# A change to a kernel

A Trainium2 kernel in raw Bass. Each change is traced through the code before it is run; then its result is given, and at the end why.

## The inputs

From the reference program:

~~~python
D_MODEL = 1024
BATCH = 1
SEQ = 256
DEPTH = 2
N_MEM = 256
HEAD_DIM = 64
MIX_WIDTH = 3 * D_MODEL // 4
MIX_HEADS = MIX_WIDTH // HEAD_DIM
MEM_HEADS = 4
MEM_WIDTH = MEM_HEADS * HEAD_DIM
NSA_KV_GROUPS = 4
NSA_GROUP_SIZE = MIX_HEADS // NSA_KV_GROUPS
KV_WIDTH = NSA_KV_GROUPS * HEAD_DIM
CMP_BLOCK = 32
CMP_STRIDE = 16
CMP_HIDDEN = 2 * HEAD_DIM
SEL_BLOCK = 64
SEL_TOPN = 16
WINDOW = 512
NSA_Q_BLOCK = 64
FORCE_SCORE = 1.0e4
NSA_IN = MIX_WIDTH + 6 * KV_WIDTH + 3 * MIX_HEADS + MEM_WIDTH
DECAY_LORA = 64
ICLR_LORA = 64
GATE_LORA = 160
RW_SHIFT = 3 * MIX_WIDTH + DECAY_LORA + ICLR_LORA + GATE_LORA
RW_IN = RW_SHIFT + MEM_WIDTH
GN_EPS = 64e-5
FFN_HIDDEN = -(-8 * D_MODEL // (3 * 256)) * 256
N_NSA = (DEPTH + 1) // 2
N_RWKV = DEPTH // 2
RMS_EPS = 1e-6
NEG_INF = -1e30
DEPTH_2 = 1
CHUNK = 128
N_SGU_GROUPS = 8
SGU_WIDTH = D_MODEL
SGU_GROUP_DIM = SGU_WIDTH // N_SGU_GROUPS
N_HEADS = 8
HEAD_DIM_2 = 128
ATTN_WIDTH = N_HEADS * HEAD_DIM_2
Q_BLOCK = 128
def setup_inputs(seed=0):
    out = dict(first_inputs(seed))
    for name, value in second_inputs(seed + 1).items():
        if name != "x":
            out[name + "_2"] = value
    return out
def setup_inputs(seed=0):
    import zlib
    import numpy as np
    out = dict(_drawn_inputs(seed))
    spreads = {}
    factors = {'norm_mem': 7.099,
     'rw_w2': 50.981,
     'rw_k_k': 24.576,
     'rw_lnx_b': 14.573,
     'nsa_gate_b': 3.416,
     'rw_a2': 3.084,
     'rw_k_a': 6.412,
     'rw_lnx_w': 7.101}
    for name, (base, spread) in spreads.items():
        noise = np.random.default_rng([zlib.crc32(name.encode()), seed]).standard_normal(out[name].shape)
        drawn = base * np.exp(spread * noise) if base else spread * noise
        out[name] = __import__('jax').numpy.asarray(drawn.astype(out[name].dtype))
    for name, factor in factors.items():
        out[name] = (out[name] * factor).astype(out[name].dtype)
    return out
~~~

## The kernel

This version passes the check below. Parts that the changes do not touch are left out, as marked.

~~~python
import math
from contextlib import ExitStack
import numpy as np
import concourse.bass as bass
from concourse import mybir
F32 = mybir.dt.float32
F32R = mybir.dt.float32r
ALU = mybir.AluOpType
ACT = mybir.ActivationFunctionType
AX = mybir.AxisListType
P = 128
D = 1024
S = 256
QT = S // P
# ... lines 15 to 20 left out
FFN = 2816
FT = FFN // P
# ... lines 23 to 26 left out
EPS = 1e-6
# ... lines 28 to 32 left out
RING = 3
SPLITS = 2
PIECES = 2
SLOT = 2048
# ... lines 37 to 65 left out
    for qt in range(QT):
# ... lines 67 to 75 left out
    for qt in range(QT):
# ... lines 77 to 103 left out
def build(nc, T, out, ctx):
# ... lines 105 to 107 left out
    def sem(name):
        if name not in sems:
            sems[name] = ctx.enter_context(nc.semaphore(name))
        return sems[name]
    CAT, cst_np = shape_constants()
    base = (nc.sbuf_base + 63) // 64 * 64
# ... lines 114 to 122 left out
    ring = place("ring", RING * SLOT)
# ... lines 124 to 149 left out
    W_HI, W_LO = 0, SPLITS * SLOT
    w_hi = place("w_hi", SPLITS * SLOT, W_HI, F32R)
# ... lines 152 to 156 left out
    x_tm = x_res.rearrange("p (q c) -> p q c", q=QT)
    tm = rows_tm.rearrange("p (q c) -> p q c", q=QT)
# ... lines 159 to 222 left out
    ssq = tiny(2 * 10).rearrange("p (r q) -> p r q", q=QT)
    rms = tiny(2 * 10).rearrange("p (r q) -> p r q", q=QT)
# ... lines 225 to 229 left out
    half_sum = tiny(4).rearrange("p (q a) -> p q a", q=QT)
    mem_fm = tuple(tiles(place(f"mem_{part}", KT * S, MEM + m * KT * S, F32R)) for m, part in enumerate(("hi", "lo")))
# ... lines 232 to 239 left out
    def sc(pr, us):
        if isinstance(us, int):
            us = slice(us, us + 1)
        part, first = (sc_parts[pr][0], 0) if us.start < 8 else (sc_parts[pr][1], 8)
# ... lines 244 to 284 left out
    gains = take(4 * D).rearrange("p (g c) -> p g c", g=4)
    GAIN = {"final_norm": 0, "sgu_norm_g_2": 1, "mix_post_g_2": 2, "ffn_post_g_2": 3}
    u_g = take(QT * D).rearrange("p (q c) -> p q c", q=QT)
# ... lines 288 to 306 left out
    bank = [ctx.enter_context(nc.psum_tensor(f"bank{i}", [P, 512], F32)) for i in range(8)]
# ... lines 308 to 364 left out
    for qt in range(QT):
# ... lines 366 to 497 left out
    assert [name for name, _ in slots].index("wo1_3") % SPLITS == EARLY_SLOT
    SCALES = ["f0", "z", "f1", "b", "f2"]
    ROW_PRODUCTS = ["wo0_3", "f0_out10", "wo1_2", "f1_out10", "wo2_3", "f2_out10"]
    slot_no = {name: n for n, (name, _) in enumerate(slots)}
    landed, total = {}, [0] * RING
# ... lines 503 to 505 left out
        landed[name] = (n % RING, total[n % RING])
    split_names = [name for name, _ in slots]
    split_no = {name: m for m, name in enumerate(split_names)}
# ... lines 509 to 515 left out
    def pieces(name):
        w = width[name] // PIECES
        return [(i * w, (i + 1) * w) for i in range(PIECES)]
    unit_done = sem("unit_done")
    slot_landed = [sem(f"slot_landed{r}") for r in range(RING)]
    bank_free = [sem(f"bank_free{b}") for b in range(8)]
    def bank_of(name, i=0):
        return bank[uses[name][i][0]]
    def filled(name):
        return unit_done, number[name] + 1
    def evacuated(name, i=0):
        b, before = uses[name][i]
# ... lines 528 to 530 left out
    def tick(own, name=None):
        name = name or own["step"]
        own["counts"][name] = own["counts"].get(name, 0) + 1
        own["last"] = (sem(name), own["counts"][name])
        return sem(name)
    def freed(own, name, i=0):
        b, before = uses[name][i]
        own["last"] = (bank_free[b], before + 1)
        return bank_free[b]
    def last(own):
        return own["last"]
# ... lines 542 to 590 left out
    def _(sp):
        sp.dma_start(x_tm, T["x"][0].rearrange("(q p) c -> p q c", p=P)).then_inc(sem("x_in"), 16)
        sp.wait_ge(sem("vec_zero"), 1)
        for dst, src in vec_loads[1::2]:
            sp.dma_start(dst, src).then_inc(sem("vec_in"), 16)
        for n, (name, loads) in enumerate(slots):
            if n >= RING:
                sp.wait_ge(sem("lo_ready"), PIECES * (n - RING + 1))
            if name == "f0_in4":
                sp.wait_ge(*filled("f0_in0"))
# ... lines 601 to 604 left out
            if name == "f1_in4":
                sp.wait_ge(unit_done, number["f1_in0"] + 1)
                for gn, g in GAIN.items():
                    src = T[gn].rearrange("(a c) -> a c", a=1) if gn == "final_norm" else T[gn]
                    sp.dma_start(gains[:, g, :], src.to_broadcast((P, D))).then_inc(sem("gains_in"), 16)
                sp.dma_start(ws_raw, T["w_spatial_2"][0].rearrange("g t s -> t g s")).then_inc(sem("ws_in"), 16)
            r = n % RING
            for dst, src in loads(ring[:, r * SLOT:(r + 1) * SLOT]):
                sp.dma_start(dst, src).then_inc(slot_landed[r], 16)
# ... lines 614 to 616 left out
            if name == "ks":
                sp.wait_ge(sem("fm_full"), 4)
                sp.dma_start(tm, T["mem"][0].rearrange("(q p) c -> p q c", p=P)).then_inc(sem("mem_in"), 16)
        for i in range(4):
            sp.wait_ge(sem("post_added"), 5 + i)
            qt, half = divmod(i, 2)
            c = slice(half * 512, (half + 1) * 512)
            sp.dma_start(out[0].rearrange("(q p) c -> p q c", p=P)[:, qt, c], tm[:, qt, c]).then_inc(sem("y_out"), 16)
        sp.wait_ge(sem("y_out"), 64)
    @block.gpsimd
    def _(pool):
        own = counter("pool_step")
# ... lines 629 to 633 left out
        for pr in PR:
            pool.wait_ge(*evacuated(f"sc{pr}_2_1"))
            for li, s in enumerate(MERGES):
                for gi in range(3):
                    n = len(MERGES) * pr + li
                    if n >= 2:
                        pool.wait_ge(*filled(f"e{(n - 2) // len(MERGES)}_{MERGES[(n - 2) % len(MERGES)]}_{gi}"))
# ... lines 641 to 644 left out
    def _(pe):
# ... lines 646 to 652 left out
        def piece(name, i):
            pe.wait_ge(sem("lo_ready"), PIECES * split_no[name] + i + 1)
        def product(o, ahl, bhl, first, final):
            pe.matmul(o, ahl[0], bhl[0], start=first, stop=False)
            pe.matmul(o, ahl[0], bhl[1], start=False, stop=False)
            return pe.matmul(o, ahl[1], bhl[0], start=False, stop=final)
        def fm_unit(name, act, half=None):
# ... lines 660 to 675 left out
        def tm_unit(name, act, half=None):
# ... lines 677 to 700 left out
        def row_unit(tag, j, n, act, rows_made=None, first=0):
            name = f"{tag}{j}"
            final = n - 1 if first == 0 else first - 1
            if rows_made is not None:
                pe.wait_ge(sem("hidden_lo"), rows_made)
            begin(name)
            w = split(name, 2)
            tile_ready(2 * j)
            def tile_product(a, qt):
                k = 2 * j + a
                for half in range(2):
                    ins = product(bank_of(f"{tag}{first}", 2 * qt + half)[:, :], [v[:, k, qt * P:(qt + 1) * P] for v in act],
                                  [v[:, a, half * 512:(half + 1) * 512] for v in w], k == 2 * first, k == 2 * final + 1)
                return ins
            if j != final:
                for a in range(2):
                    piece(name, a)
                    for qt in range(QT):
                        ins = tile_product(a, qt)
            else:
                piece(name, 1)
                for qt in range(QT):
                    for a in range(2):
                        ins = tile_product(a, qt)
                    if qt == 0:
                        ins.then_inc(sem("tile0_done"), 1)
            ins.then_inc(unit_done, 1)
# ... lines 728 to 749 stand in the diff
            fm_event[0] += 1
            for j in range(4):
                pe.wait_ge(sem(ready), value + j * step)
                for a in range(2):
                    for qt in range(QT):
                        k = 2 * j + a
                        src = tm[:, qt, k * P:(k + 1) * P]
                        ins = pe.transpose(bank[4 + j][:, a * S + qt * P:a * S + (qt + 1) * P], src, ident)
                ins.then_inc(sem("fm_full"), 1)
        def residual_to_fm(base, ready):
            fm_event[0] += 1
            for qt in range(QT):
                for half in range(2):
                    pe.wait_ge(*ready(2 * qt + half))
                    for k in range(4 * half, 4 * half + 4):
                        ins = pe.transpose(bank[base + k // 2][:, (k % 2) * S + qt * P:(k % 2) * S + (qt + 1) * P],
                                           x_tm[:, qt, k * P:(k + 1) * P], ident)
# ... lines 767 to 769 left out
        def spread_scale(tag):
            name = f"scale_{tag}"
            begin(name)
            pe.wait_ge(sem("diagonal_ready"), SCALES.index(tag) + 1)
# ... lines 774 to 779 left out
        def tile_ready(k):
            if expected[0] is not None and k % 2 == 0:
                pe.wait_ge(sem("fm_lo"), expected[0] + k // 2 + 1)
                if k == KT - 2:
                    expected[0] = None
# ... lines 785 to 820 left out
        def attention(which, between=None):
# ... lines 822 to 1315 left out
        residual_to_fm(4, lambda i: (sem("post_added"), i + 1))
        ffn("f2")
    @block.scalar
    def _(act):
        own = counter("act_step")
        tiles2 = lambda a: a.rearrange("p i t -> p (i t)")
        copy = ACT.Identity
# ... lines 1323 to 1325 left out
        for dst, src in vec_loads[0::2]:
            act.dma_start(dst, src).then_inc(sem("vec_in"), 16)
        def squares(r, src):
            if last(own):
                act.wait_ge(*last(own))
            act.activation(sbuf_p, src[:, 0, :], ACT.Square, accum_out=ssq[:, r, 0:1]).then_inc(tick(own, "sq_act"), 1)
        roots = [0]
        def root(r):
            roots[0] += 1
            act.wait_ge(sem("ms_ready"), roots[0])
            act.activation(rms[:, r, :], ssq[:, r, :], ACT.Sqrt).then_inc(tick(own, "rt_ready"), 1)
# ... lines 1337 to 1348 left out
        for dst, src in smalls:
# ... lines 1350 to 1353 left out
        def from_banks(outs, base=4):
            e = fm_event[0]
            fm_event[0] += 1
            for j in range(4):
                act.wait_ge(sem("fm_full"), 4 * e + j + 1)
                for k in (2 * j, 2 * j + 1):
                    for dst, gain in outs:
                        b = bank[base + j][:, (k % 2) * S:(k % 2 + 1) * S]
                        if gain is None:
                            ins = act.activation(dst[0][:, k, :], b, copy)
                        else:
                            ins = act.activation(dst[0][:, k, :], b, copy, scale=V(*gain(k)))
                ins.then_inc(tick(own, "fm_hi"), 1)
        split_at = [0]
        def ahead(name):
            split_to(split_end(name))
        def split_to(end):
            while split_at[0] < end:
                m = split_at[0]
                split_at[0] += 1
                new = split_names[m]
                r, v = landed[new]
                act.wait_ge(slot_landed[r], v)
                if m >= SPLITS:
                    act.wait_ge(*filled(split_names[m - SPLITS]))
                if new in MEM_UNITS:
                    w = w_hi[:, (m % SPLITS) * SLOT:(m % SPLITS + 1) * SLOT].rearrange("p (k n) -> p k n", k=KT)
                    raw = ring[:, r * SLOT:(r + 1) * SLOT].rearrange("p (k n) -> p k n", k=KT)
                    for k in range(KT):
                        ins = act.activation(w[:, k, :], raw[:, k, :], copy, scale=V("norm_mem", 8 * int(new[-1]) + k))
                        if k % (KT // PIECES) == KT // PIECES - 1:
                            ins.then_inc(tick(own, "hi_ready"), 1)
                    continue
# ... lines 1387 to 1392 stand in the diff
        def two(name):
            return bank_of(name)[:, :].rearrange("p (q c) -> p q c", q=2)
        def exps(n):
            kind, i = heads[n]
            act.wait_ge(sem("nmax_ready"), n + 1)
            if n >= 2:
                act.wait_ge(sem("pt_full"), n - 1)
            for qt, c, nk in head_parts(n)[4]:
                src = score_bank(n) if kind == "mem1" else sbuf_s[:, (n % 2) * 512:]
# ... lines 1402 to 1405 left out
        def copy_pt(n):
# ... lines 1407 to 1410 left out
            act.activation(sbuf_pt[:, (n % 2) * 512:(n % 2) * 512 + w], pt_bank[:, 0:w], copy).then_inc(tick(own, "pt_copied"), 1)
        def attention(which, between=None, to_end=False):
            st = STAGES[which]
            for n in range(st[0], st[-1] + (3 if to_end else 2)):
                if n in st:
                    exps(n)
                if to_end:
                    between(n - st[0])
                if n - 1 in st:
                    copy_pt(n - 1)
                if between and not to_end and n in st:
                    between(n - st[0])
        def high_hidden(tag, j):
            act.wait_ge(sem("hidden_ready"), hid_base[tag] + j + 1)
            act.activation(hT[0][:, j, :], hidden[:, j % 2, :], copy).then_inc(tick(own, "hidden_hi"), 1)
        def linear(names, outs):
            for name in names:
                ahead(name)
                if name in outs:
                    evac(name, *outs[name])
# ... lines 1431 to 1450 stand in the diff
        def ffn(tag, base):
            for j in range(FT):
                ahead(f"{tag}_in{j}")
                act.wait_ge(*evacuated(f"{tag}_in{j}"))
                if j >= 2:
                    act.wait_ge(sem("hidden_ready"), hid_base[tag] + j - 1)
                act.activation(silu[:, j % 2, :], scaled[:, j % 2, 0:S], ACT.Silu).then_inc(tick(own, "silu_ready"), 1)
                if j:
                    high_hidden(tag, j - 1)
            high_hidden(tag, FT - 1)
            for j in range(FT // 2 - 1):
# ... lines 1462 to 1475 left out
        def pair_copy(s):
# ... lines 1477 to 1479 left out
            for p in range(2):
                act.wait_ge(sem("pair_pt"), 2 * s + p + 1)
                act.activation(sbuf_pt[:, p * 512:p * 512 + w], bank[6 + p][:, 0:w], copy).then_inc(tick(own, "pair_copied"), 1)
        def queries(j):
            act.wait_ge(*filled(f"q{j}"))
# ... lines 1485 to 1488 left out
            ins.then_inc(freed(own, f"q{j}"), 1)
        def hidden_rows(v):
            act.wait_ge(*filled(f"hid{v}"))
            act.activation(hid[:, v, :], bank_of(f"hid{v}")[:, 0:4 * NCMP],
                           ACT.Gelu_apprx_tanh).then_inc(freed(own, f"hid{v}"), 1)
# ... lines 1494 to 1588 left out
        for j in range(3):
            for n, dst, b0 in (("w2", sg, "rw_w0"), ("a2", iclr, "rw_a0")):
                act.wait_ge(*filled(f"{n}_{j}"))
                act.activation(dst[:, 2 * j, :], bank_of(f"{n}_{j}")[:, 0:S], ACT.Sigmoid, bias=V(b0, 2 * j))
                act.activation(dst[:, 2 * j + 1, :], bank_of(f"{n}_{j}")[:, S:2 * S], ACT.Sigmoid,
                                        bias=V(b0, 2 * j + 1)).then_inc(freed(own, f"{n}_{j}"), 1)
# ... lines 1595 to 1613 left out
        def scale_gate(i):
            act.wait_ge(sem("bonus_ready"), i + 1)
            act.activation(g_fm[:, i, :], g_fm[:, i, :], copy, scale=V("rw_lnx_w", i)).then_inc(tick(own, "gate_scaled"), 1)
        for pr in PR:
            for w in range(3):
                if pr == 0 and w == 2:
                    act.wait_ge(*filled("z8"))
                    for r in PR:
                        act.activation(tt[r], C("chunk_ident").unsqueeze(1).to_broadcast((P, H, CH)), copy).then_inc(tick(own, "ident_set"), 1)
                    act.wait_ge(*filled("crT"))
                    act.activation(fm_of["wo1"][0][:, 6:8, :], two("crT"), copy).then_inc(tick(own, "cross_hi"), 1)
# ... lines 1625 to 1656 left out
        for j in range(3):
            act.wait_ge(sem("mix1_ready"), j + 1)
            act.activation(fm_of["wo1"][0][:, 2 * j:2 * j + 2, :], mix_fm[:, 2 * j:2 * j + 2, :], copy).then_inc(tick(own, "mix1_hi"), 1)
# ... lines 1660 to 1675 left out
        def rows_out(name, dst, func):
            act.wait_ge(*filled(name))
            for qt in range(QT):
                ins = act.activation(dst[:, qt, :], two(name)[:, qt, :], func, scale=row_total[:, qt:qt + 1])
            ins.then_inc(freed(own, name), 1)
        part = lambda dst, j: dst[:, :, j * 256:(j + 1) * 256]
        for j in range(4):
            ahead(f"sv{j}")
            if j == 0:
                act.wait_ge(sem("diagonal_ready"), SCALES.index("b") + 1)
# ... lines 1686 to 1700 left out
        def block2_rows(name):
            dst = {"su": u_g, "ga": sga, "gb": sgb}[name[:2]]
# ... lines 1703 to 1706 left out
            n = st[0] + m
            if n in st:
                exps(n)
            if n - 1 in st:
                copy_pt(n - 1)
            block2_rows(name)
        block2_rows("gb2")
        rows_out("gb3", part(sgb, 3), ACT.Sigmoid)
# ... lines 1715 to 1721 stand in the diff
        ahead("wo2_3")
        root(8)
        ffn("f2", 2 * FT)
        root_table()
        post_squares(1, "f2_out0", f"f2_out{FT // 2 - 1}")
    @block.vector
    def _(dve):
        own = counter("dve_step")
        flat = lambda a: a.rearrange("p i t -> p (i t)")
        norms, inverses, scales, posts = [0], [0], [0], [0]
        def mean_square(r, src):
            dve.tensor_tensor_reduce(out=sbuf_s[:, :], in0=src[:, 1, :], in1=src[:, 1, :], scale=1.0, scalar=0.0,
                                              op0=ALU.mult, op1=ALU.add, accum_out=ssq[:, r, 1:2]).then_inc(tick(own), 1)
# ... lines 1735 to 1737 left out
            dve.tensor_scalar(ssq[:, r, :], ssq[:, r, :], 1.0 / D, EPS, ALU.mult, ALU.add).then_inc(tick(own, "ms_ready"), 1)
        def inverse(r):
            inverses[0] += 1
            dve.wait_ge(sem("rt_ready"), inverses[0])
            dve.reciprocal(rms[:, r, :], rms[:, r, :]).then_inc(tick(own), 1)
# ... lines 1743 to 1746 left out
        def scale_rows(r, src, dst):
            inverse(r)
            for qt in range(QT):
                ins = dve.tensor_scalar(dst[:, qt, :], src[:, qt, :], rms[:, r, qt:qt + 1], None, ALU.mult)
            ins.then_inc(tick(own, "tm_ready"), 1)
        def scale_diagonal(scale):
            if scales[0]:
                dve.wait_ge(*filled(f"scale_{SCALES[scales[0] - 1]}"))
            scales[0] += 1
            for qt in range(QT):
                ins = dve.tensor_scalar(diagonal[:, qt, :], ident, scale[:, qt:qt + 1], None, ALU.mult)
            ins.then_inc(tick(own, "diagonal_ready"), 1)
        def scale_rows_ready(tag):
            evac(f"scale_{tag}", row_scale, bank_of(f"scale_{tag}")[:, 0:S])
# ... lines 1761 to 1784 stand in the diff
            fm_event[0] += 1
            for j in range(4):
                dve.wait_ge(sem("fm_hi"), 4 * e + j + 1)
                for k in (2 * j, 2 * j + 1):
                    for dst, gain in outs:
                        b = bank[base + j][:, (k % 2) * S:(k % 2 + 1) * S]
                        hi = dst[0][:, k, :].bitcast(F32)
                        if gain is None:
                            ins = dve.tensor_tensor(dst[1][:, k, :], b, hi, ALU.subtract)
                        else:
                            ins = dve.scalar_tensor_tensor(out=dst[1][:, k, :], in0=b, scalar=V(*gain(k)), in1=hi,
                                                           op0=ALU.mult, op1=ALU.subtract)
                ins.then_inc(tick(own, "fm_lo"), 1)
        split_at = [0]
        def ahead(name):
            split_to(split_end(name))
        def low_piece(m, i):
            r, _ = landed[split_names[m]]
            lo, hi = pieces(split_names[m])[i]
            dve.wait_ge(sem("hi_ready"), PIECES * m + i + 1)
            c = slice((m % SPLITS) * SLOT + lo, (m % SPLITS) * SLOT + hi)
            dve.tensor_tensor(w_lo[:, c], ring[:, r * SLOT + lo:r * SLOT + hi], w_hi[:, c].bitcast(F32),
                              ALU.subtract).then_inc(tick(own, "lo_ready"), 1)
        def split_to(end):
            while split_at[0] < end:
                m = split_at[0]
                split_at[0] += 1
                new = split_names[m]
                r, _ = landed[new]
                if new in MEM_UNITS:
                    wh, wl = [w[:, (m % SPLITS) * SLOT:(m % SPLITS + 1) * SLOT].rearrange("p (k n) -> p k n", k=KT) for w in (w_hi, w_lo)]
                    raw = ring[:, r * SLOT:(r + 1) * SLOT].rearrange("p (k n) -> p k n", k=KT)
                    for k in range(KT):
                        if k % (KT // PIECES) == 0:
                            dve.wait_ge(sem("hi_ready"), PIECES * m + k // (KT // PIECES) + 1)
# ... lines 1820 to 1834 left out
        def evac(name, dst, src=None):
            dve.wait_ge(*filled(name))
            dve.tensor_copy(dst, bank_of(name)[:, :] if src is None else src).then_inc(freed(own, name), 1)
        def two(name):
            return bank_of(name)[:, :].rearrange("p (q c) -> p q c", q=2)
        def product_tile(final, i):
            if i == 0:
                dve.wait_ge(sem("tile0_done"), ROW_PRODUCTS.index(final) + 1)
            if i == 2:
                dve.wait_ge(*filled(final))
        def residual(tag, final):
            for i in range(4):
                product_tile(final, i)
                o = x_tm[:, i // 2, (i % 2) * 512:(i % 2 + 1) * 512]
                dve.tensor_tensor(o, bank_of(tag, i)[:, :], o, ALU.add).then_inc(freed(own, tag, i), 1)
            dve.wait_ge(*last(own))
        def maxima(n):
# ... lines 1852 to 1860 left out
            for qt, c, nk in head_parts(n)[4]:
                o = (n % 2) * 512 + c
                dve.tensor_tensor_reduce(
                    out=sbuf_s[:, o:o + nk], in0=score_bank(n)[:, c:c + nk], in1=C("causal")[:, c:c + nk], scale=1.0,
                    scalar=-3e38, op0=ALU.add, op1=ALU.max, accum_out=nmax[:, n, qt:qt + 1]).then_inc(tick(own), 1)
            dve.wait_ge(*last(own))
            dve.tensor_scalar(nmax[:, n, :], nmax[:, n, :], -1.0, None, ALU.mult).then_inc(tick(own, "nmax_ready"), 1)
        def finish(n):
            kind, i = heads[n]
            dve.wait_ge(sem("o_full"), n + 1)
            dve.reciprocal(coef[:, n, :], rsum[:, n, :]).then_inc(tick(own), 1)
# ... lines 1872 to 1878 left out
        def attention(which, between=None, to_end=False, after=None):
# ... lines 1880 to 1891 left out
        def low_hidden(j, base):
            dve.wait_ge(sem("hidden_hi"), base + j + 1)
            dve.tensor_tensor(hT[1][:, j, :], hidden[:, j % 2, :], hT[0][:, j, :].bitcast(F32),
                              ALU.subtract).then_inc(tick(own, "hidden_lo"), 1)
        def ffn(tag, base):
            for j in range(FT):
                if j == 0:
                    scale_rows_ready(tag)
                dve.wait_ge(*filled(f"{tag}_in{j}"))
                dve.tensor_tensor(scaled[:, j % 2, :].rearrange("p (b t) -> p b t", b=2), two(f"{tag}_in{j}"), scaled_pair(),
                                  ALU.mult).then_inc(freed(own, f"{tag}_in{j}"), 1)
                ahead(f"{tag}_in{j}")
                dve.wait_ge(sem("silu_ready"), base + j + 1)
# ... lines 1905 to 1920 left out
        def lay_blocks(v):
            for gp in range(2):
                dve.wait_ge(*filled(f"dup{v}"))
# ... lines 1924 to 1932 left out
                ins.then_inc(freed(own, f"dup{v}", gp), 1)
        def pair_maxima(s):
# ... lines 1935 to 1944 left out
            for p in range(2):
                for qt, c, nk in pair_segments(s):
                    o = p * 512 + c
                    dve.tensor_tensor_reduce(
                        out=sbuf_s[:, o:o + nk], in0=bank[4 + p][:, c:c + nk], in1=C("dist")[:, c:c + nk], scale=1.0,
                        scalar=-3e38, op0=ALU.add, op1=ALU.max, accum_out=pair_max[:, s, p, qt:qt + 1]).then_inc(tick(own), 1)
# ... lines 1951 to 1954 left out
        def pair_finish(s):
            kind, i = PAIRS[s]
            dve.wait_ge(sem("pair_o"), s + 1)
            dve.reciprocal(pair_coef[:, s], pair_sum[:, s]).then_inc(tick(own), 1)
# ... lines 1959 to 1980 left out
        def compressed_softmax():
            dve.wait_ge(sem("pad_zero"), 1)
            for p in range(2):
                dve.wait_ge(*filled(f"cs{p}"))
# ... lines 1985 to 1991 left out
                ins.then_inc(freed(own, f"cs{p}"), 1)
# ... lines 1993 to 2000 left out
        def compressed_probabilities():
            dve.wait_ge(sem("ecmp_ready"), 1)
            dve.tensor_reduce(c_cmp, sv[:, :, 0:NCMP], AX.X, ALU.add).then_inc(tick(own), 1)
# ... lines 2004 to 2009 left out
            dve.reciprocal(c_cmp, c_cmp).then_inc(tick(own), 1)
# ... lines 2011 to 2014 left out
        def compressed_finish():
            part = zshift[:, 0:2 * 384].rearrange("p (b h r d) -> p b h r d", b=2, h=2, r=R)
            for j in range(4):
                qt, gp = divmod(j, 2)
                dve.wait_ge(*filled(f"oc{j}"))
                dve.tensor_tensor(part[:, j % 2],
                                  bank_of(f"oc{j}")[:, 0:384].rearrange("p (h r d) -> p h r d", h=2, r=R),
                                  cc4[:, :, qt, gp].unsqueeze(3).to_broadcast((P, 2, R, DH)),
                                  ALU.mult).then_inc(freed(own, f"oc{j}"), 1)
                dve.wait_ge(*last(own))
                dst = tm[:, qt, gp * 384:(gp + 1) * 384]
                dve.tensor_tensor(dst, dst, part[:, j % 2].rearrange("p h r d -> p (h r d)"), ALU.add).then_inc(tick(own), 1)
        def step_end(s):
            if s == 0:
                evac("kc", flat(kcvT[:, 0]))
                dve.wait_ge(*filled("glT"))
                dve.wait_ge(sem("small_in"), 16 * SMALL_DMAS)
                dve.tensor_tensor(gates, two("glT")[:, :, 0:3 * H], gate_b.unsqueeze(1).to_broadcast((P, QT, 3 * H)),
                                  ALU.add).then_inc(freed(own, "glT"), 1)
# ... lines 2034 to 2129 left out
        def prepare(step):
# ... lines 2131 to 2139 left out
            if step == 2:
                for j in range(3):
                    dve.wait_ge(*filled(f"kb_{j}"))
                    part = flat(kk[:, 2 * j:2 * j + 2, :])
                    dve.scalar_tensor_tensor(out=part, in0=part, scalar=-1.0, in1=bank_of(f"kb_{j}")[:, :],
                                             op0=ALU.mult, op1=ALU.mult).then_inc(freed(own, f"kb_{j}"), 1)
# ... lines 2146 to 2161 left out
        for part, (o, n) in ((mu_rest, VEC["rw_mu"]), (rate_rest, VEC["rw_k_a"])):
            dve.tensor_scalar(part, vec[:, o:o + n], -1.0, 1.0, ALU.mult, ALU.add).then_inc(tick(own, "rest_ready"), 1)
        mix("z9")
        mix("z10")
        dve.wait_ge(*filled("qm1"))
        dve.scalar_tensor_tensor(out=qmem[:, :].rearrange("p (b t) -> p b t", b=2), in0=two("qm1"), scalar=DH ** -0.5, in1=scaled_pair(),
                                 op0=ALU.mult, op1=ALU.mult).then_inc(freed(own, "qm1"), 1)
# ... lines 2169 to 2183 left out
        def dve_hop(hop, c):
            rq = slice((c % 2) * CH, (c % 2 + 1) * CH)
            if hop == "z":
                dve.wait_ge(*filled(f"z{c}c"))
                for p in range(2):
                    y = y0[c // 2][rq, p * 384:(p + 1) * 384]
                    dve.wait_ge(*evacuated(f"y0{c // 2}_{p}"))
                    dve.tensor_tensor(y, bank_of(f"z{c}c", p)[rq, 0:384], y, ALU.add).then_inc(freed(own, f"z{c}c", p), 1)
            if hop == "late" and c < 3:
                dve.wait_ge(*filled(f"h{c}c"))
# ... lines 2194 to 2196 left out
                if c:
                    dve.tensor_tensor(new, h, state[:, c % 2], ALU.add).then_inc(freed(own, f"h{c}c"), 1)
                    dve.wait_ge(*last(own))
                    dve.tensor_tensor(new, new, decay, ALU.mult).then_inc(tick(own, "state_ready"), 1)
                else:
                    dve.tensor_tensor(new, h, decay, ALU.mult).then_inc(freed(own, f"h{c}c"), 1)
# ... lines 2203 to 2209 left out
        def add_bonus(i):
# ... lines 2211 to 2213 left out
            dve.scalar_tensor_tensor(out=bonus[:, i, :], in0=bonus[:, i, :], scalar=V("rw_lnx_b", i), in1=g_fm[:, i, :],
                                     op0=ALU.add, op1=ALU.mult).then_inc(tick(own, "bonus_ready"), 1)
# ... lines 2216 to 2219 left out
        for pr in PR:
            for j, p in SCORE_BLOCKS:
                dve.wait_ge(*filled(f"sc{pr}_{j}_{p}"))
                u = p * NT + 2 * j
                dve.tensor_tensor(sc(pr, slice(u, u + 2)).rearrange("p u (c b) t -> p (u c) (b t)", c=2),
                                  bank_of(f"sc{pr}_{j}_{p}")[:, :].rearrange("p (c t) -> p c t", c=4),
                                  wmask, ALU.mult).then_inc(freed(own, f"sc{pr}_{j}_{p}"), 1)
# ... lines 2227 to 2231 left out
            if pr:
                dve.wait_ge(sem("cross_hi"), 1)
                dve.tensor_tensor(fm_of["wo1"][1][:, 6:8, :], two("crT"), fm_of["wo1"][0][:, 6:8, :].bitcast(F32),
                                  ALU.subtract).then_inc(freed(own, "crT"), 1)
        for pr in PR:
            for s in MERGES:
                if pr and ("e", s) in CHAIN_SLOTS:
                    dve_hop(*CHAIN_SLOTS["e", s])
                for gi in range(3):
                    name = f"t{pr}_{s}_{gi}"
                    dve.wait_ge(*filled(name))
                    us = slice(4 * gi, 4 * gi + 4)
                    dve.tensor_tensor(tt[pr][:, us, :], bank_of(name)[:, 0:4 * CH].rearrange("p (u t) -> p u t", u=4),
                                      tt[pr][:, us, :], ALU.add).then_inc(freed(own, name), 1)
# ... lines 2246 to 2265 left out
        for j in range(3):
            dve.wait_ge(*filled(f"gm_{j}"))
            t = slice(2 * j, 2 * j + 2)
            dve.scalar_tensor_tensor(out=flat(y_fm[:, t, :]), in0=bank_of(f"gm_{j}")[:, :],
                                              scalar=-1.0 / DH, in1=flat(y_fm[:, t, :]), op0=ALU.mult, op1=ALU.add).then_inc(freed(own, f"gm_{j}"), 1)
        split_to(split_no["wo1_0"] + 1)
        dve.wait_ge(*filled("gv"))
        dve.tensor_scalar(narrow[0:H, :], bank_of("gv")[0:H, 0:S], 1.0 / DH, GN_EPS,
                          ALU.mult, ALU.add).then_inc(freed(own, "gv"), 1)
# ... lines 2275 to 2287 left out
        dve.reciprocal(narrow[0:H, :], narrow[0:H, :]).then_inc(tick(own, "rstd_ready"), 1)
        weigh(1), weigh(2)
        dve.wait_ge(*last(own))
        for j in range(3):
            dve.wait_ge(*filled(f"gr_{j}"))
            ts = slice(2 * j, 2 * j + 2)
            dve.tensor_tensor(flat(y_fm[:, ts, :]), bank_of(f"gr_{j}")[:, :], flat(y_fm[:, ts, :]), ALU.mult).then_inc(freed(own, f"gr_{j}"), 1)
            dve.wait_ge(*last(own))
            dve.tensor_tensor(mix_fm[:, ts, :], y_fm[:, ts, :], bonus[:, ts, :], ALU.add).then_inc(tick(own, "mix1_ready"), 1)
# ... lines 2297 to 2309 left out
        dve.wait_ge(sem("gains_in"), 16 * len(GAIN))
# ... lines 2311 to 2313 left out
        for qt in range(QT):
# ... lines 2315 to 2320 left out
        dve.tensor_tensor(row_total, rms[:, 5, :], rms[:, 6, :], ALU.mult).then_inc(tick(own), 1)
# ... lines 2322 to 2328 left out
        for j in range(2):
            dve.wait_ge(*filled(f"wsT{j}"))
            dve.tensor_tensor(wsT[:, 4 * j:4 * j + 4, :],
                                       bank_of(f"wsT{j}")[:, :].rearrange("p (g t) -> p g t", g=4),
                                       C("tri").unsqueeze(1).to_broadcast((P, 4, P)), ALU.mult).then_inc(freed(own, f"wsT{j}"), 1)
        bnv = bn.rearrange("p (q a s) -> p q a s", q=2, a=2)
        mvv = mv[:, 0:4].rearrange("p (q s) -> p q s", q=2)
        def spatial_norm(part):
# ... lines 2337 to 2340 left out
            if part == 1:
# ... lines 2342 to 2344 left out
                dve.tensor_scalar(mv[:, 4:6], mvv[:, :, 1], EPS, None, ALU.add).then_inc(tick(own, "lnvar_ready"), 1)
            if part == 2:
                dve.wait_ge(sem("lnstd_ready"), 1)
                dve.reciprocal(mv[:, 4:6], mv[:, 4:6]).then_inc(tick(own), 1)
# ... lines 2349 to 2357 left out
        dve.wait_ge(*filled("sf"))
        dve.tensor_tensor(narrow[0:NFH], bank_of("sf")[0:NFH, 0:S], row_scale[0:NFH], ALU.mult).then_inc(freed(own, "sf"), 1)
        def queries(j):
            ahead(f"fq{j}")
            dve.wait_ge(*filled(f"fq{j}"))
            dve.scalar_tensor_tensor(out=q2[:, 2 * j:2 * j + 2, :], in0=two(f"fq{j}"), scalar=P ** -0.5, in1=scaled_pair(),
                                     op0=ALU.mult, op1=ALU.mult).then_inc(freed(own, f"fq{j}"), 1)
        queries(0)
        dve.wait_ge(*filled("sfT"))
        dve.tensor_tensor(tmpf[:, 0], two("sfT")[:, :, 0:NFH],
                                   b_forget.unsqueeze(1).to_broadcast((P, QT, NFH)), ALU.add).then_inc(freed(own, "sfT"), 1)
# ... lines 2369 to 2379 left out
        for j in range(4):
            ahead(f"fk{j}")
            dve.wait_ge(*filled(f"fk{j}"))
            dve.tensor_tensor(k2[:, 2 * j:2 * j + 2, :], two(f"fk{j}"), scaled_pair(), ALU.mult).then_inc(freed(own, f"fk{j}"), 1)
            spatial_norm(j)
            if j == 1:
                dve.wait_ge(*filled("cc"))
                dve.tensor_scalar(ccum[0:NFH, :], bank_of("cc")[0:NFH, 0:S], -1.0, None, ALU.mult).then_inc(freed(own, "cc"), 1)
        for j in range(4):
            ahead(f"fv{j}")
            dve.wait_ge(*filled(f"fv{j}"))
            for qt in range(QT):
                ins = dve.tensor_scalar(v_a[:, qt, j * 256:(j + 1) * 256], two(f"fv{j}")[:, qt, :], row_total[:, qt:qt + 1], None, ALU.mult)
            ins.then_inc(freed(own, f"fv{j}"), 1)
        def spatial_gate(js):
            for j in js:
                dve.wait_ge(*filled(f"sgu{j}"))
                qt, half = divmod(j, 2)
                dve.wait_ge(*evacuated(f"su{2 * half}")), dve.wait_ge(*evacuated(f"su{2 * half + 1}"))
                for a in range(4):
                    g = 4 * half + a
                    u = u_g[:, qt, g * P:(g + 1) * P]
                    ins = dve.scalar_tensor_tensor(out=u, in0=bank_of(f"sgu{j}")[:, a * P:(a + 1) * P],
                                                   scalar=vecs2[:, g:g + 1], in1=u, op0=ALU.add, op1=ALU.mult)
                ins.then_inc(freed(own, f"sgu{j}"), 1)
        def part(a, j):
            return a[:, :, j * 256:(j + 1) * 256]
        def gate_spatial(j):
            dve.wait_ge(*evacuated(f"ga{j}"))
            dve.wait_ge(*last(own))
            dve.tensor_tensor(part(u_g, j), part(u_g, j), part(sga, j), ALU.mult).then_inc(tick(own), 1)
        def combine(j):
            dve.wait_ge(*evacuated(f"gb{j}"))
            dve.wait_ge(*last(own))
            dve.tensor_tensor(part(tm, j), part(tm, j), part(sgb, j), ALU.mult).then_inc(tick(own), 1)
            dve.wait_ge(*last(own))
            dve.tensor_tensor(part(tm, j), part(tm, j), part(u_g, j), ALU.add).then_inc(tick(own, "tm_ready"), 1)
# ... lines 2417 to 2421 left out
            ahead(name)
            if m in (4, 5):
                spatial_gate((2 * m - 8, 2 * m - 7))
            if n - 2 in st:
                finish(n - 2)
            if m >= 5 and m < 9:
                gate_spatial(m - 5)
        combine(0), combine(1)
        ahead("gb2")
# ... lines 2431 to 2444 stand in the diff
    "rw_k_k", "rw_k_a", "rw_r_k", "rw_lnx_w", "rw_lnx_b", "final_norm", "mix_pre_g_2", "w_in_2", "b_forget_2",
    "sgu_norm_g_2", "w_spatial_2", "b_spatial_2", "w_out_2", "mix_post_g_2", "ffn_pre_g_2", "w_gate_2", "w_up_2",
    "w_down_2", "ffn_post_g_2"]
def kernel(**inputs):
    import numpy as _np
    import concourse.bacc as _bacc
    from concourse import mybir as _mybir
    from concourse.bass_utils import run_bass_kernel_spmd as _run
    nc = _bacc.Bacc("TRN2", target_bir_lowering=False, num_devices=1)
# ... lines 2454 to 2461 left out
    out = nc.dram_tensor("out_0", (1, S, D), F32, kind="ExternalOutput").ap()
# ... lines 2463 to 2465 left out
~~~

## The check

Each version is built for the chip and then run in the instruction-level simulator with its race detector on. The run must end, and the outputs must be finite and agree with the reference within bounds. A version can fail by a data race, a semaphore race, a deadlock, NaN or inf, wrong values, a read of memory that it has not written, or a refusal by the build. The simulator fills memory that was never written with NaN and refuses most reads of bytes that still belong to an earlier tile.

## Change 1, to the kernel above

~~~diff
--- before.py
+++ after.py
@@ -728,22 +728,27 @@
         def last_rows(tag, n, act, rows_made=None):
             pair = (n - 2, n - 1)
             w = {j: split(f"{tag}{j}", 2) for j in pair}
-            for qt in range(QT):
+            def last_product(j, a, qt, half):
+                k = 2 * j + a
+                return product(bank_of(f"{tag}0", 2 * qt + half)[:, :], [v[:, k, qt * P:(qt + 1) * P] for v in act],
+                               [v[:, a, half * 512:(half + 1) * 512] for v in w[j]], k == 0, k == 2 * n - 1)
+            for j in pair:
+                if rows_made is not None:
+                    pe.wait_ge(sem("hidden_lo"), rows_made + 2 * j + 2)
+                tile_ready(2 * j)
+                piece(f"{tag}{j}", 1)
+                for a in range(2):
+                    for half in range(2):
+                        ins = last_product(j, a, 0, half)
+            ins.then_inc(sem("tile0_done"), 1)
+            for half in range(2):
                 for j in pair:
-                    if qt == 0:
-                        if rows_made is not None:
-                            pe.wait_ge(sem("hidden_lo"), rows_made + 2 * j + 2)
-                        tile_ready(2 * j)
-                        piece(f"{tag}{j}", 1)
                     for a in range(2):
-                        k = 2 * j + a
-                        for half in range(2):
-                            ins = product(bank_of(f"{tag}0", 2 * qt + half)[:, :], [v[:, k, qt * P:(qt + 1) * P] for v in act],
-                                          [v[:, a, half * 512:(half + 1) * 512] for v in w[j]], k == 0, k == 2 * n - 1)
-                    if qt:
+                        ins = last_product(j, a, 1, half)
+                    if half:
                         ins.then_inc(unit_done, 1)
-                if qt == 0:
-                    ins.then_inc(sem("tile0_done"), 1)
+                if half == 0:
+                    ins.then_inc(sem("half_done"), 1)
         fm_event = [0]
         def to_fm(ready, value, step=0):
             e = fm_event[0]
@@ -1387,6 +1392,15 @@
                 for lo, hi in pieces(new):
                     act.activation(w_hi[:, (m % SPLITS) * SLOT + lo:(m % SPLITS) * SLOT + hi],
                                    ring[:, r * SLOT + lo:r * SLOT + hi], copy).then_inc(tick(own, "hi_ready"), 1)
+        def high_pieces(m, which):
+            assert m == split_at[0]
+            r, v = landed[split_names[m]]
+            act.wait_ge(slot_landed[r], v)
+            act.wait_ge(*filled(split_names[m - SPLITS]))
+            for i in which:
+                lo, hi = pieces(split_names[m])[i]
+                act.activation(w_hi[:, (m % SPLITS) * SLOT + lo:(m % SPLITS) * SLOT + hi],
+                               ring[:, r * SLOT + lo:r * SLOT + hi], copy).then_inc(tick(own, "hi_ready"), 1)
         def evac(name, dst, func=copy, scale=1.0, src=None):
             act.wait_ge(*filled(name))
             act.activation(dst, bank_of(name)[:, :] if src is None else src, func, scale=scale).then_inc(freed(own, name), 1)
@@ -1431,20 +1445,25 @@
         def root_table():
             act.wait_ge(*last(own))
             act.activation(bn[:, 1:2], C("ones")[:, 0:1], ACT.Sqrt).then_inc(tick(own), 1)
-        def post_squares(n, tag, final, between=None):
+        def post_squares(n, tag, final, after=None):
             for qt in range(QT):
-                if qt and between:
-                    ahead(between)
                 if qt == 0:
                     act.wait_ge(sem("tile0_done"), ROW_PRODUCTS.index(final) + 1)
-                else:
-                    act.wait_ge(*filled(final))
                 for half in range(2):
+                    if qt and half == 0:
+                        act.wait_ge(sem("half_done"), n + 1)
+                    if qt and half:
+                        if after:
+                            high_pieces(split_no[after], (0,))
+                        act.wait_ge(*filled(final))
                     act.wait_ge(*last(own))
                     act.activation(sbuf_p[:, half * 512:(half + 1) * 512], bank_of(tag, 2 * qt + half)[:, :], ACT.Square,
                                    accum_out=half_sum[:, qt, half:half + 1]).then_inc(tick(own, "post_squared"), 1)
                 act.wait_ge(sem("post_mean"), 2 * n + qt + 1)
                 act.activation(rms[:, 7 + 2 * n, qt:qt + 1], ssq[:, 7 + 2 * n, qt:qt + 1], ACT.Sqrt).then_inc(tick(own, "post_root"), 1)
+            if after:
+                high_pieces(split_no[after], (1,))
+                split_at[0] += 1
         def rows_ahead(tag):
             for j in range(3):
                 ahead(f"{tag}_{j}")
@@ -1715,7 +1734,7 @@
         root_table()
         from_banks([(fm_of["wo2"], None)])
         ahead("wo2_0"), ahead("wo2_1")
-        post_squares(0, "wo2_0", "wo2_3", "wo2_2")
+        post_squares(0, "wo2_0", "wo2_3", "f2_in0")
         act.wait_ge(sem("post_added"), 2)
         squares(8, x_tm)
         from_banks([(fm_of["f2"], lambda k: ("ffn_pre_g_2", k))])
@@ -1761,24 +1780,35 @@
             dve.wait_ge(*last(own))
         def scaled_pair():
             return row_scale.unsqueeze(1).to_broadcast((P, 2, S))
-        def post_norm(n, tag, gain, base, dst, between=None):
+        def post_norm(n, tag, final, gain, base, dst, after=None):
             r = 7 + 2 * n
             for qt in range(QT):
-                if qt and between:
-                    ahead(between)
-                dve.wait_ge(sem("post_squared"), 4 * n + 2 * qt + 2)
-                dve.tensor_tensor(ssq[:, r, qt:qt + 1], half_sum[:, qt, 0:1], half_sum[:, qt, 1:2], ALU.add).then_inc(tick(own), 1)
+                total, first, second = ssq[:, r, qt:qt + 1], half_sum[:, qt, 0:1], half_sum[:, qt, 1:2]
+                for half in range(2):
+                    c = slice(half * 512, (half + 1) * 512)
+                    if qt and half and after:
+                        low_piece(split_no[after], 0)
+                    dve.wait_ge(sem("post_squared"), 4 * n + 2 * qt + half + 1)
+                    if half == 0:
+                        dve.tensor_scalar(total, first, 1.0 / D, EPS, ALU.mult, ALU.add).then_inc(tick(own), 1)
+                    else:
+                        dve.wait_ge(*summed)
+                        dve.scalar_tensor_tensor(out=total, in0=second, scalar=1.0 / D, in1=total,
+                                                 op0=ALU.mult, op1=ALU.add).then_inc(tick(own, "post_mean"), 1)
+                    summed = last(own)
+                    dve.tensor_tensor(u_g[:, qt, c], bank_of(tag, 2 * qt + half)[:, :], gains[:, GAIN[gain], c],
+                                      ALU.mult).then_inc(freed(own, tag, 2 * qt + half), 1)
+                dve.wait_ge(sem("post_root"), 2 * n + qt + 1)
                 dve.wait_ge(*last(own))
-                dve.tensor_scalar(ssq[:, r, qt:qt + 1], ssq[:, r, qt:qt + 1], 1.0 / D, EPS, ALU.mult, ALU.add).then_inc(tick(own, "post_mean"), 1)
-                dve.wait_ge(sem("post_root"), 2 * n + qt + 1)
                 dve.reciprocal(rms[:, r, qt:qt + 1], rms[:, r, qt:qt + 1]).then_inc(tick(own), 1)
                 dve.wait_ge(*last(own))
                 for half in range(2):
                     c = slice(half * 512, (half + 1) * 512)
-                    dve.scalar_tensor_tensor(out=u_g[:, qt, c], in0=bank_of(tag, 2 * qt + half)[:, :], scalar=rms[:, r, qt:qt + 1],
-                                             in1=gains[:, GAIN[gain], c], op0=ALU.mult, op1=ALU.mult).then_inc(freed(own, tag, 2 * qt + half), 1)
-                    dve.wait_ge(*last(own))
-                    dve.tensor_tensor(dst[:, qt, c], base[:, qt, c], u_g[:, qt, c], ALU.add).then_inc(tick(own, "post_added"), 1)
+                    dve.scalar_tensor_tensor(out=dst[:, qt, c], in0=u_g[:, qt, c], scalar=rms[:, r, qt:qt + 1], in1=base[:, qt, c],
+                                             op0=ALU.mult, op1=ALU.add).then_inc(tick(own, "post_added"), 1)
+            if after:
+                low_piece(split_no[after], 1)
+                split_at[0] += 1
         fm_event = [0]
         def from_banks(outs, base=4):
             e = fm_event[0]
@@ -2431,14 +2461,14 @@
         combine(2), combine(3)
         from_banks([(fm_of["wo2"], None)])
         ahead("wo2_0"), ahead("wo2_1")
-        post_norm(0, "wo2_0", "mix_post_g_2", x_tm, x_tm, "wo2_2")
+        post_norm(0, "wo2_0", "wo2_3", "mix_post_g_2", x_tm, x_tm, "f2_in0")
         from_banks([(fm_of["f2"], lambda k: ("ffn_pre_g_2", k))])
         mean_square(8, x_tm)
         ahead("wo2_3")
         inverse(8)
         scale_diagonal(rms[:, 8, :])
         ffn("f2", 2 * FT)
-        post_norm(1, "f2_out0", "ffn_post_g_2", x_tm, tm)
+        post_norm(1, "f2_out0", f"f2_out{FT // 2 - 1}", "ffn_post_g_2", x_tm, tm)
 INPUTS = [
     "x", "mem", "norm1", "norm_mem", "w_mem_kv", "w_o", "norm2", "w_ffn_in", "w_ffn_out", "nsa_w_in", "nsa_gate_b",
     "nsa_cmp_pos", "nsa_cmp_w1", "nsa_cmp_w2", "rw_w_in", "rw_mu", "rw_w0", "rw_w2", "rw_a0", "rw_a2", "rw_g2",
~~~

### Trace

1. Hunks in order.
 - `last_rows` (PE): qt 0 keeps its pair order. qt 1 now runs half 0 for both units, then half 1 for both. It touches banks of `{tag}0` uses 0..3, `tile0_done`, new `half_done`, `unit_done`.
 - `high_pieces` (ACT): new helper that writes `w_hi` pieces of one unit and increments `hi_ready`.
 - `post_squares` (ACT): waits per half, and splits `f2_in0` around the squares; touches `sbuf_p`, `half_sum`, `split_at`.
 - The ACT call passes `"f2_in0"` in place of `"wo2_2"`.
 - `post_norm` (DVE): mean taken in two steps, gain product into `u_g` first, then one fused scale and add; `low_piece` calls; touches `ssq`, `rms`, `u_g`, `dst`, `bank_free`, `post_mean`, `post_added`.
 - The DVE calls gain a `final` argument.

2. PE order, tag `wo2`, n = 4, pair (2, 3). qt 0: j=2 gives k=4,5 and j=3 gives k=6,7, into uses 0 and 1; the last matmul increments `tile0_done`. qt 1, half 0: j=2 and then j=3 into use 2, then `half_done`. Half 1: j=2 into use 3, `unit_done` for `wo2_2`; j=3 into use 3, `unit_done` for `wo2_3`. Each output receives k=4..7 once, and stop falls at k=7, its last k. `start=first` is k==0, never true here, so no clear is repeated. For `f2_out`, n = 11: pair (9, 10), k=18..21, stop at 21.

3. Is a `unit_done` early for its weights? `wo2_2` is counted after its half 1, a 1 product, its last use of `w`. The Trainium skill's TensorE page says matmuls start and complete in program order, so all earlier reads of that slot are over. The two increments still come in unit order. Closed. The waits on `hidden_lo`, `tile_ready` and `piece(...,1)` all happen in the qt 0 pass, before the qt 1 reads. piece 1 is the second `lo_ready` of the unit, so it covers piece 0.

4. Count of `half_done`. ACT waits `n + 1`: 1 for `post_squares(0,...)` and 2 for `post_squares(1,...)`. The producer increments once per `last_rows` call. Would f0 or f1 also call it, and satisfy the waits early? The PE `ffn` body and every call of `last_rows` are in left-out lines. `row_unit` has a full branch for `j == final` that increments `tile0_done` itself, and `final = n - 1 if first == 0` serves tags starting at 0. `wo1_2` closes a product whose last unit is index 2 with `first` not 0, so it needs `row_unit`. The printed lines do not show whether f0 and f1 use `last_rows`. If both did, the count would be 2 before `wo2`, and ACT would read use 2 during PE writes. This remains an open risk. One hint is that ACT's `ffn` runs `range(FT // 2 - 1)`, j = 0..9, against a pair that finishes unit 9 only near the end; that fits `row_unit` for the residual tags, without proving it.

5. Bank conflicts, given two calls. ACT reads use 2 after `half_done`, when PE is on use 3. ACT reads use 3 after `act.wait_ge(*filled(final))`. DVE waits `post_squared` 4n+2qt+half+1: for n=0 these are 1, 2, 3, 4, and for n=1 5..8. ACT ticks one per half in the same order. DVE thus reads a bank only after ACT's square of it has completed, while ACT moves to another. No pair shares a bank. The `freed` order per bank is one each, as before.

6. Does `assert m == split_at[0]` hold? `split_end` is left out. The old text called `ahead("wo2_0"), ahead("wo2_1")`, then `ahead("wo2_2")` between tiles, then `ahead("wo2_3")`. `last_rows` needs `wo2_3` split in its qt 0 pass, before `tile0_done`, and ACT waited `tile0_done` before `ahead("wo2_2")`. So `ahead("wo2_1")` must already split `wo2_3`, giving split_at of at least no(wo2_3)+1. A later unit `f2_in0` needs `filled("wo2_2")`, which comes after `tile0_done`; had `ahead("wo2_1")` asked for it, ACT would still proceed later, but the new helper takes it as the next unit. With an end of index + SPLITS + 1, split_at is exactly `f2_in0`, if it follows `wo2_3` in `slots`. The assert agrees.

7. Slot reuse. `f2_in0` uses w slot m % 2, that of `split_names[m - 2]` = `wo2_2`. ACT waits `filled("wo2_2")` before piece 0. PE has then read both w_hi and w_lo of it. DVE's `low_piece` waits `hi_ready` 2m+1, which follows ACT's wait, so the w_lo write is ordered too. Piece 1: ACT ticks 2m+2 after the qt 1 root, DVE waits 2m+2. No other split lies between the two pieces, so both counts keep their order. Each engine then adds 1 to its own `split_at`, and `ahead("wo2_3")` goes on to `f2_in1`.

8. Deadlock? ACT: half_done, square, landing of `f2_in0`, filled `wo2_2`, piece 0, filled `wo2_3`, square, `post_mean`. PE needs nothing of ACT or DVE past the qt 0 pass. SP loads `f2_in0` once `lo_ready` reaches 2·(n−2), i.e. `wo2_1` split, which DVE did in `ahead("wo2_0")` or earlier. DVE's low piece 0 waits on a tick ACT makes before its fourth square. DVE's `post_mean` for qt 1 follows the fourth square, ACT then issues root, then piece 1; DVE's last `low_piece` follows `post_added`. No cycle.

9. Mean. half 0: `total` = first/D + EPS, then `summed = last(own)`. half 1: `dve.wait_ge(*summed)` precedes the read of `total`; result is (first+second)/D + EPS, the same value. `post_mean` ticks once per qt, matching `2 * n + qt + 1`. `low_piece` between them changes `own["last"]`, but `summed` was saved before. Closed.

10. Gain product. `u_g` is written by `tensor_tensor` from one PSUM and one SBUF operand; legal, one PSUM input. Then `post_root`, wait on `last(own)` (the half 1 product), reciprocal, wait, fused op (u_g·rms + base). The Vector page warns that DRAIN does not protect a same-engine read after write; the waits here cover both u_g halves and `rms`. `gains` was waited for by `gains_in`. The old u_g readers are earlier DVE ops: `combine` waits on `last(own)` between stages and `from_banks` follows on the same queue, behind `fm_hi`. In n=1 qt 0, `u_g` was last read in n=0, and `mean_square(8)` waits on `last(own)` after that.

11. In-place `dst = base = x_tm` is elementwise with equal patterns, so nothing shifts. For n=1 the destination is `tm`, as before. `post_added` still ticks four per call in qt, half order, so PE's `i + 1` and `5 + i` and SP's `5 + i` hold. ACT's wait for 2 covers all of qt 0 for `squares(8)`. `mean_square(8)` reads qt 1 after `from_banks`, whose `fm_hi` depends on PE having waited for `post_added` 4.

12. ACT scratch. `sbuf_p` halves are rewritten after `act.wait_ge(*last(own))`; after `high_pieces` the last tick is `hi_ready`, later on the same queue, and the Trainium skill states strict FIFO for that queue. `squares(8)` waits the same way.

13. Weighing. Printed lines show no fault. The riskiest access is ACT's read of use 2 under `half_done`, closed by `act.wait_ge(sem("half_done"), n + 1)` provided only wo2 and f2 call `last_rows`. The forecast is a pass, with a race on that bank as the alternative.

Verdict before the run: it passes the check (chance of passing: 77 in 100).

### Result

The version passed the check. It also gave the right result on a Trainium2 chip.

## Why change 1 passed

A near version failed with a data race:

~~~text
PsumBankConflict: PSUM bank conflict (core 0): Activation READ(bank0) and the earlier DVE READ(bank0) both use PSUM bank 0, partitions 0-31, and nothing orders them: the earlier instruction is DVE instruction #1111 and engine Activation is only synchronized with DVE instructions through #1110.
Prior Instruction I-13950 : DVE TensorTensor wait:S[tile0_done]>=5 out=[dt.float32@arena_67_set+24576:[[28672, 128], [1, 512]]] in=[dt.float32@bank0_set:[[512, 128], [1, 512]], dt.float32@arena_67_set+22528:[[28672, 128], [1, 512]]] op=AluOpType.mult  update:S[dve_step]++1
[cut]
~~~

From that version to this one:

~~~diff
--- before.py
+++ after.py
@@ -1785,25 +1785,21 @@
             for qt in range(QT):
                 total, first, second = ssq[:, r, qt:qt + 1], half_sum[:, qt, 0:1], half_sum[:, qt, 1:2]
-                if qt == 0:
-                    dve.wait_ge(sem("tile0_done"), ROW_PRODUCTS.index(final) + 1)
                 for half in range(2):
                     c = slice(half * 512, (half + 1) * 512)
-                    if qt and half == 0:
-                        dve.wait_ge(sem("half_done"), n + 1)
-                    if qt and half:
-                        if after:
-                            low_piece(split_no[after], 0)
-                        dve.wait_ge(*filled(final))
+                    if qt and half and after:
+                        low_piece(split_no[after], 0)
+                    dve.wait_ge(sem("post_squared"), 4 * n + 2 * qt + half + 1)
+                    if half == 0:
+                        dve.tensor_scalar(total, first, 1.0 / D, EPS, ALU.mult, ALU.add).then_inc(tick(own), 1)
+                    else:
+                        dve.wait_ge(*summed)
+                        dve.scalar_tensor_tensor(out=total, in0=second, scalar=1.0 / D, in1=total,
+                                                 op0=ALU.mult, op1=ALU.add).then_inc(tick(own, "post_mean"), 1)
+                    summed = last(own)
                     dve.tensor_tensor(u_g[:, qt, c], bank_of(tag, 2 * qt + half)[:, :], gains[:, GAIN[gain], c],
-                                      ALU.mult).then_inc(tick(own), 1)
-                    if half == 0:
-                        dve.wait_ge(sem("post_squared"), 4 * n + 2 * qt + 1)
-                        dve.tensor_scalar(total, first, 1.0 / D, EPS, ALU.mult, ALU.add).then_inc(freed(own, tag, 2 * qt), 1)
-                dve.wait_ge(sem("post_squared"), 4 * n + 2 * qt + 2)
+                                      ALU.mult).then_inc(freed(own, tag, 2 * qt + half), 1)
+                dve.wait_ge(sem("post_root"), 2 * n + qt + 1)
                 dve.wait_ge(*last(own))
-                dve.scalar_tensor_tensor(out=total, in0=second, scalar=1.0 / D, in1=total,
-                                         op0=ALU.mult, op1=ALU.add).then_inc(tick(own, "post_mean"), 1)
-                dve.wait_ge(sem("post_root"), 2 * n + qt + 1)
-                dve.reciprocal(rms[:, r, qt:qt + 1], rms[:, r, qt:qt + 1]).then_inc(freed(own, tag, 2 * qt + 1), 1)
+                dve.reciprocal(rms[:, r, qt:qt + 1], rms[:, r, qt:qt + 1]).then_inc(tick(own), 1)
                 dve.wait_ge(*last(own))
                 for half in range(2):
~~~

The easiest place to break is the gain product, which reads the same `wo2` banks that ACT squares. The near version guarded DVE's first read with only `dve.wait_ge(sem("tile0_done"), ROW_PRODUCTS.index(final) + 1)`, which is 4 + 1 = 5, as the message prints. That wait orders DVE after PE and says nothing about ACT. ACT's square waits for the same `tile0_done` value, so DVE's read of bank0 (#1111) and the ACT read stood unordered, with ACT synchronized only through #1110. The ACT instruction is not named; likely it is the square of tile 0, half 0. The printed offsets fit tile 0: 24576 - 22528 = 2048, the distance from `gains` row 2 to the start of `u_g`. That distance is the same for both halves; the `tile0_done` wait on the DVE instruction, which stands just before the first product, points to half 0.

This version puts `dve.wait_ge(sem("post_squared"), 4 * n + 2 * qt + half + 1)` before each product: 1 to 4 for n = 0, 5 to 8 for n = 1. ACT increments it on the square itself, so DVE enters a bank only after ACT's read is complete, while ACT moves to another use.

The rule, from the message and from the Trainium skill's PSUM page, is that two engines on one bank and quadrant must be ordered, even when both only read. The page measured wrong data for such reads on trn2. The near version was not run on a chip.

The trace in hindsight. The forecast was right. Step 5 decided it: "DVE reads a bank only after ACT's square of it has completed". That is exactly the order the near version lacked. Step 13 instead ranks ACT's read under `half_done` as riskiest, a different pair from the one the near version failed on. No conclusion of a step is false, but step 11 gives PE a `5 + i` wait on `post_added` that the printed lines show only for SP. Steps 4 and 6 rested on left-out lines: the callers of `last_rows`, and `split_end` with the order of `slots`. The pass shows that `assert m == split_at[0]` holds, and makes it likely that no earlier call of `last_rows` meets the `half_done` wait too soon. Step 5 also took the four uses as four different banks, though the bank table is left out.

To carry over. When a change lets a second engine read a PSUM bank straight from the matmul result, check that one of the two readers is ordered after the other's completion and not only after the producer's, since two reads of one bank and quadrant also conflict.
